# A change to a kernel

A Trainium2 kernel in raw Bass. Each change is traced through the code before it is run; then its result is given, and at the end why.

## The inputs

From the reference program:

~~~python
D_MODEL = 1024
BATCH = 1
SEQ = 512
DEPTH = 2
SSM_GROUP = 16
N_GROUPS = D_MODEL // SSM_GROUP
SSM_STATE = 64
N_HEADS = 16
HEAD_DIM = D_MODEL // N_HEADS
ATTN_DIM = N_HEADS * HEAD_DIM
D_FF = 4 * D_MODEL
Q_BLOCK = 128
N_A_LAYERS = DEPTH // 2
N_B_LAYERS = DEPTH - N_A_LAYERS
RMS_EPS = 1e-6
DT_MIN = 1e-3
DT_MAX = 1e-1
DEPTH_2 = 1
MEM_LEN = 256
DIFF_HEADS = 8
DIFF_HEAD_DIM = 64
DIFF_V_DIM = 2 * DIFF_HEAD_DIM
DIFF_QK_WIDTH = DIFF_HEADS * 2 * DIFF_HEAD_DIM
DIFF_WIDTH = DIFF_HEADS * DIFF_V_DIM
CONV_WIDTH = D_MODEL
CONV_K = 3
MEM_HEADS = 4
MEM_HEAD_DIM = 256
MEM_WIDTH = MEM_HEADS * MEM_HEAD_DIM
N_BRANCH = 3
D_FF_2 = 4 * D_MODEL
NORM_EPS = 1e-6
MASK_VALUE = -1e30
SPLIT_SIZES = (DIFF_QK_WIDTH, DIFF_QK_WIDTH, DIFF_WIDTH, 3 * CONV_WIDTH, MEM_WIDTH, N_BRANCH * D_MODEL)
SPLIT_POINTS = tuple(int(v) for v in np.cumsum(SPLIT_SIZES)[:-1])
PROJ_WIDTH = int(sum(SPLIT_SIZES))
_drawn_inputs = setup_inputs
def setup_inputs(seed=0):
    out = dict(first_inputs(seed))
    for name, value in second_inputs(seed + 1).items():
        if name != "x":
            out[name + "_2"] = value
    return out
def setup_inputs(seed=0):
    import zlib
    import numpy as np
    out = dict(_drawn_inputs(seed))
    spreads = {}
    factors = {'ssm_a_re': 64.0,
     'norm_mem_g_2': 8.0,
     'q_norm_g_2': 6.577,
     'k_norm_g_2': 6.163,
     'lam_k1_2': 2.997,
     'lam_q2_2': 24.141,
     'lam_k2_2': 64.0,
     'subln_g_2': 11.855,
     'mq_norm_g_2': 8.0,
     'mk_norm_g_2': 8.0,
     'norm_mlp_g_2': 3.802}
    for name, (base, spread) in spreads.items():
        noise = np.random.default_rng([zlib.crc32(name.encode()), seed]).standard_normal(out[name].shape)
        drawn = base * np.exp(spread * noise) if base else spread * noise
        out[name] = __import__('jax').numpy.asarray(drawn.astype(out[name].dtype))
    for name, factor in factors.items():
        out[name] = (out[name] * factor).astype(out[name].dtype)
    return out
~~~

## The kernel

This version passes the check below. Parts that the changes do not touch are left out, as marked.

~~~python
import math
from contextlib import ExitStack
import numpy as np
import concourse.bass as bass
from concourse import mybir
F32 = mybir.dt.float32
F32R = mybir.dt.float32r
ACT = mybir.ActivationFunctionType
ALU = mybir.AluOpType
AX = mybir.AxisListType
P = 128
D = 1024
L = 512
KC = D // P
TB = L // P
# ... lines 16 to 32 left out
MH = 4
ML = 256
MB = ML // P
STAGES = [("glu", 16)]
# ... lines 37 to 44 left out
FIRST, COUNT, NSLAB = {}, dict(STAGES), 0
for _n, _c in STAGES:
    FIRST[_n] = NSLAB
    NSLAB += _c
RAW = 4
# ... lines 50 to 54 left out
class Slab:
    def __init__(self, at, idx, it, body):
        self.at, self.idx, self.it, self.body = at, idx, it, body
    def done(self, d=0):
        n = self.at + d + 1
        return n if self.it is None else self.it * self.body + n
    def raw_full(self, d=0):
        n = 16 * ((self.at + d) // RAW + 1)
        return n if self.it is None else self.it * (16 * self.body // RAW) + n
    def chunk(self, per=1):
        n = self.idx // per
        return n if self.it is None else self.it * (self.body // per) + n
class Counts:
    def __init__(self):
        self.n, self.it, self.per = {}, None, {}
    def up(self, sem, by=1):
        self.n[sem] = self.n.get(sem, 0) + by
        return self.now(sem)
    def now(self, sem, d=0):
        n = self.n.get(sem, 0) + d
        return n if self.it is None or not self.per.get(sem) else self.it * self.per[sem] + n
def loop(eng, cnt, times, per):
    before = {s: cnt.n.get(s, 0) for s in per}
    with eng.Fori(0, times) as it:
        cnt.it, cnt.per = it, per
        yield it
        cnt.it, cnt.per = None, {}
# ... lines 82 to 84 left out
def slabs(eng, cnt, name, per, body=4, peel=0):
    first, count = FIRST[name], COUNT[name]
    if first + count == NSLAB:
        peel = count // body
    for s in range(min(peel * body, count)):
        yield Slab(first + s, s, None, 0)
    turns = count // body - peel
    if count % body or turns < 2:
        for s in range(peel * body, count):
            yield Slab(first + s, s, None, 0)
        return
    for it in loop(eng, cnt, turns, per):
        for s in range(body):
            yield Slab(first + peel * body + s, peel * body + s, it, body)
def two_blocks(nc, a):
    ctx = ExitStack()
    base = 16512
    KB = 1024
# ... lines 103 to 110 left out
    XH, XL = at("x_hi", P1 * KB, [KC, L], F32R), at("x_lo", (P1 + 16) * KB, [KC, L], F32R)
    AH, AL = at("a_hi", P2 * KB, [KC, L], F32R), at("a_lo", (P2 + 16) * KB, [KC, L], F32R)
    QH, QL = at("q_hi", P3 * KB, [KC, L], F32R), at("q_lo", (P3 + 16) * KB, [KC, L], F32R)
    KH, KL = at("k_hi", P4 * KB, [KC, L], F32R), at("k_lo", (P4 + 16) * KB, [KC, L], F32R)
    VH2, VL2 = at("v2_hi", P2 * KB, [TB, D], F32R), at("v2_lo", (P2 + 16) * KB, [TB, D], F32R)
    NE = TB * (TB + 1) // 2 * P
# ... lines 117 to 126 left out
    D_E = [at(f"dif_e{i}", (48 + 5 * i) * KB, [NE]) for i in range(2)]
# ... lines 128 to 131 left out
    MXH, MXL = at("mem_xh", (P2 + 8) * KB, [KC, ML], F32R), at("mem_xl", (P2 + 16) * KB, [KC, ML], F32R)
# ... lines 133 to 144 left out
    S = ss("ssm_s", G * NK * 4, [G, NK])
# ... lines 146 to 175 left out
    RB = sm("rms", [L])
    T, T2, SQ, ACC, PSQ = (sm(n, [L]) for n in ("t", "t2", "sq", "acc", "psq"))
    VAL = at("val", (P2 + 28) * KB, [L])
    ident = sm("ident", [P])
    onesd = sm("ones", [P])
    bo64 = sm("ones64", [P])
# ... lines 182 to 190 left out
    MBUF = (T, VAL, at("val2", (P2 + 24) * KB, [L]), at("val3", (P2 + 30) * KB, [L]))
# ... lines 192 to 201 left out
    with ctx:
        LIN = [pb("lin0"), pb("lin1")]
        SCP = ctx.enter_context(nc.psum_tensor("sc", [P, 2 * 512], F32))
# ... lines 205 to 223 left out
        s_used, s_evac = sem("slab_used"), sem("slab_evac")
        s_x, s_hid = sem("x_ready"), sem("hid_ready")
        s_t, s_h = sem("t_ready"), sem("h_ready")
# ... lines 227 to 230 left out
        s_sig, s_sq, s_tp = sem("sig_ready"), sem("square_ready"), sem("transposed")
# ... lines 232 to 235 left out
        s_sc, s_mx, s_e, s_p = sem("scores_done"), sem("max_ready"), sem("exp_ready"), sem("probs_ready")
# ... lines 237 to 258 left out
        def _(sp):
# ... lines 260 to 272 left out
            def z_load(h):
                sp.wait_ge(s_zd[h], 16 * CH)
                sp.dma_start(ZB[:, h * KC // ZP:(h + 1) * KC // ZP, :],
                             a["z"][h * D // ZP:(h + 1) * D // ZP].rearrange("(n p) t -> p n t", p=P)).then_inc(s_zb[h], 16)
# ... lines 277 to 289 left out
            def forget_rows(pair, par):
                h, f = 2 * pair + par, FROW[par]
                sp.wait_ge(s_sc, 3 * (h - 1))
                for r, (dst, src) in enumerate(((FQB, FPH), (FQB, FPL), (FKB, FNH), (FKB, FNL))):
                    sp.dma_start(dst[f + r:f + r + 1, par, :].bitcast(F32), src[h:h + 1, :].bitcast(F32)).then_inc(s_frow[par], 16)
            qkv0 = FIRST["fox_qkv"]
            first, last = (qkv0 + 6) // RAW * RAW, -(-(qkv0 + 30) // RAW) * RAW
# ... lines 297 to 312 left out
        def _(pe):
            c = Counts()
            def linear(sl, xh, xl, cols=L, mid=None, ready=None, mid_at=3):
                b = (sl.at) % 2
                pe.wait_ge(s_lo, sl.done())
                if sl.at >= 2:
                    pe.wait_ge(s_evac, sl.done(-2))
                out = LIN[b][:, 0:cols]
                for k in range(KC):
                    if ready is not None:
                        pe.wait_ge(s_x, ready(k))
                    if k == mid_at and mid is not None:
                        mid()
                    w = slice(k * P, (k + 1) * P)
                    nc.tensor.matmul(out, WH[:, b, w], xh[:, k, 0:cols], start=(k == 0), stop=False)
                    nc.tensor.matmul(out, WH[:, b, w], xl[:, k, 0:cols], start=False, stop=False)
                    last = nc.tensor.matmul(out, WL[:, b, w], xh[:, k, 0:cols], start=False, stop=(k == KC - 1))
                last.then_inc(s_used, 1)
            def mean_square(cols=L, wait=True):
                pe.wait_ge(s_ss, c.up(s_ss))
                nc.tensor.matmul(AUX[:, 0:cols], onesd[:], ACC[:, 0:cols], start=True, stop=True).then_inc(s_ms, 1)
            def chunks(n=KC, per=1):
                x0 = c.now(s_x)
                c.up(s_x, n)
# ... lines 337 to 346 stand in the diff
                pe.wait_ge(s_usq, h + 1)
                for b in range(h * BATCHES // 2, (h + 1) * BATCHES // 2):
                    last = nc.tensor.matmul(AUX[:], bo16, Y[:, b * GB:(b + 1) * GB, :].rearrange("p g k -> p (g k)"),
# ... lines 350 to 405 left out
            stage("glu", QH, QL, ready=chunks())
            def mlp(name):
                ready = chunks()
                hid0 = c.now(s_hid)
                buf = [(AH, AL), (QH, QL)]
                for part in ("up0", "up1", "down0", "up2", "down1", "up3", "down2", "down3"):
                    q = int(part[-1])
                    if part[:-1] == "up":
                        stage(f"{name}.{part}", XH, XL, L, ready, True)
                        ready = None
                    else:
                        pe.wait_ge(s_hid, hid0 + KC * (q + 1))
# ... lines 418 to 424 stand in the diff
                        last = nc.tensor.transpose(TR[0][:, b * P:(b + 1) * P], t[:, b * P:(b + 1) * P], ident[:])
                    last.then_inc(s_tp, 1)
                before = None
                for sl in slabs(pe, c, name, {s_x: 4}, peel=1):
# ... lines 429 to 440 stand in the diff
                for qb in (q for bank in BANKS for q in bank):
                    n = (qb + 1) * P
                    out = CS[qb]
# ... lines 444 to 449 left out
            def causal_transposes(E):
# ... lines 451 to 458 left out
                last.then_inc(s_tp, 1)
            def causal_values(out, vh, vl, ph, pl, cols):
                for kb in range(TB):
# ... lines 462 to 464 left out
                    dst = out[:, kb * P:L]
# ... lines 466 to 475 left out
            def values_turn():
                for b in range(TB):
                    last = nc.tensor.transpose(TR[1][:, b * P:(b + 1) * P], T2[:, b * P:(b + 1) * P], ident[:])
                last.then_inc(s_tp, 1)
            qkv = [Slab(FIRST["fox_qkv"] + i, i, None, 0) for i in range(COUNT["fox_qkv"])]
            def probs_out(pair, par):
# ... lines 482 to 493 left out
                for kb in range(TB):
                    product(kb, True)
                product(TB - 1, False).then_inc(s_o, 1)
            X0 = c.now(s_x)
            early = [Slab(FIRST["fox_o"] + i, i, None, 0) for i in range(2)]
            def fox_o_part(sl, chunks_of):
# ... lines 500 to 503 left out
                for k in chunks_of:
                    pe.wait_ge(s_x, X0 + 2 * (k + 1))
                    w = slice(k * P, (k + 1) * P)
                    nc.tensor.matmul(LIN[b][:], WH[:, b, w], QH[:, k, :], start=(k == 0), stop=False)
                    nc.tensor.matmul(LIN[b][:], WH[:, b, w], QL[:, k, :], start=False, stop=False)
# ... lines 509 to 515 stand in the diff
            pe.wait_ge(s_evac, qkv[2].done())
            values_turn()
            for pair in range(HEADS // 2):
                more = pair + 1 < HEADS // 2
                nxt = qkv[3 * pair + 3:3 * pair + 6]
                if more:
                    linear(nxt[0], XH, XL)
                else:
                    fox_o_part(early[0], range(KC - 1))
                pe.wait_ge(s_e, c.up(s_e, TB))
# ... lines 526 to 529 left out
                if more:
                    linear(nxt[1], AH, AL, mid=lambda: probs_out(pair, 0), mid_at=5)
# ... lines 532 to 537 left out
                if more:
                    linear(nxt[2], AH, AL)
                probs_out(pair, 1)
                pe.wait_ge(s_e, c.up(s_e, TB))
# ... lines 542 to 545 left out
            c.up(s_x, HEADS)
            for sl in early:
                fox_o_part(sl, range(KC - 1, KC))
            for i in range(2, COUNT["fox_o"]):
                linear(Slab(FIRST["fox_o"] + i, i, None, 0), QH, QL)
            mlp("mlp2")
            def final_mean_squares():
# ... lines 553 to 575 stand in the diff
                    for i, qb in enumerate(bank):
                        n, q = (qb + 1) * P, slice(qb * P, (qb + 1) * P)
                        nc.tensor.matmul(CS[qb], QH[rows, h, q], KH[rows, h, 0:n], start=(i == 0), stop=False)
                        nc.tensor.matmul(CS[qb], QH[rows, h, q], KL[rows, h, 0:n], start=False, stop=False)
                        nc.tensor.matmul(CS[qb], QL[rows, h, q], KH[rows, h, 0:n], start=False, stop=False)
                for bank in BANKS:
# ... lines 582 to 593 stand in the diff
                    dif_scores(h + 1, 0)
                linear(Slab(FIRST["conv"] + 3 * h + 2, 3 * h + 2, None, 0), XH, XL)
                pe.wait_ge(s_pl, c.up(s_pl, 3))
                causal_values(TR[0], VH2, VL2, D_PH, D_PL, slice(h * P, (h + 1) * P))
                if h + 1 < DH:
                    pe.wait_ge(s_e, c.up(s_e, TB))
                    dif_scores(h + 1, 1)
                pe.wait_ge(s_sq, c.up(s_sq))
                nc.tensor.matmul(AUX[:], onesd[:], SQ[:], start=True, stop=True).then_inc(s_ms, 1)
            c.up(s_x, 2 * DH)
            def mixed(name, xh, xl):
                for sl in slabs(pe, c, name, {}, peel=1):
                    if sl.idx % 2 == 0:
                        linear(sl, XH, XL)
                    else:
                        if sl.idx == 1:
                            pe.wait_ge(s_x, c.now(s_x))
                        linear(sl, xh, xl)
            mixed("dif_o", QH, QL)
# ... lines 613 to 623 stand in the diff
                    for j in range(2):
                        ch = 2 * h + j
                        nc.tensor.matmul(MS[qb], QH[:, ch, q], MKH[:, ch, :], start=(j == 0), stop=False)
                        nc.tensor.matmul(MS[qb], QH[:, ch, q], MKL[:, ch, :], start=False, stop=False)
# ... lines 628 to 640 stand in the diff
                    for kb in range(MB):
                        last = nc.tensor.transpose(TR[kb][:, qb * P:(qb + 1) * P], M_E[:, qb, kb * P:(kb + 1) * P], ident[:])
# ... lines 643 to 648 stand in the diff
                    cols = slice((2 * h + j) * P, (2 * h + j + 1) * P)
                    for kb in range(MB):
                        nc.tensor.matmul(MO[j][:], MVH[:, kb, cols], M_PH[:, kb, :], start=(kb == 0), stop=False)
                        nc.tensor.matmul(MO[j][:], MVH[:, kb, cols], M_PL[:, kb, :], start=False, stop=False)
                        last = nc.tensor.matmul(MO[j][:], MVL[:, kb, cols], M_PH[:, kb, :], start=False, stop=(kb == MB - 1))
                    last.then_inc(s_o, 1)
            stage("mem_o", QH, QL, ready=chunks())
            stage("merge_o", KH, KL, ready=chunks())
            mlp("mlp3")
        @block.scalar
        def _(act):
# ... lines 660 to 669 left out
            def hi(dst, src, scale=1.0):
                nc.scalar.activation(dst, src, ACT.Copy, scale=scale).then_inc(s_h, 1)
            def root(y, ms, per=D, ready=s_ms):
                act.wait_ge(ready, c.up(ready))
# ... lines 674 to 676 left out
            def root_and_half_square(y, ms, t, per):
                root(y, ms, per)
                act.wait_ge(s_rt, c.now(s_rt))
                nc.scalar.activation(t, y, ACT.Square, scale=0.5 ** 0.5).then_inc(s_rt, 1)
                c.up(s_rt)
            act.dma_start(T2[:, 0:5 * G], a["ssm_s"]).then_inc(s_in[0], 16)
            for dst, name in ((Bre, "b_re"), (Bim, "b_im"), (GR, "gain_r")):
                act.dma_start(dst[:], a[name]).then_inc(s_in[5], 16)
            for dst, name in ((Cre, "c_re"), (Cim, "c_im")):
                act.dma_start(dst[:], a[name]).then_inc(s_in[4], 16)
# ... lines 687 to 708 left out
            act.wait_ge(s_rt, c.now(s_rt))
# ... lines 710 to 776 left out
            def mlp(name, next_gain, squares=False):
                root(RB[:], AUX[:])
                buf = (AH, QH)
                for part in ("up0", "up1", "down0", "up2", "down1", "up3", "down2", "down3"):
                    q = int(part[-1])
                    up = part[:-1] == "up"
                    for sl in slabs(act, c, f"{name}.{part}", {s_t: 4} if up else {}):
                        split_hi(sl)
                        if up:
                            act.wait_ge(s_t, c.up(s_t))
                            hi(row(buf[q % 2], sl.chunk()), T2[:])
                        elif q == QUARTERS - 1 and next_gain:
                            act.wait_ge(s_evac, sl.done())
                            n = sl.chunk()
                            for g, dst in next_gain:
                                hi(row(dst, n), row(R, n), gain(g, n))
                            if squares:
# ... lines 794 to 802 stand in the diff
            split_hi(Slab(FIRST["fox_f"], 0, None, 0))
            act.dma_start(lamv[:], a["lamv"]).then_inc(s_in[3], 16)
            hd = slice(0, HEADS)
            def fox_slab(j):
                return Slab(FIRST["fox_qkv"] + j, j, None, 0)
            def fox_q_hi(j):
                act.wait_ge(s_evac, fox_slab(j).done())
                for par in range(2):
                    hi(FQB[HALF[par], par, :], T[HALF[par], :])
                    nc.scalar.activation(FQA[HALF[par], par, :], T[HALF[par], :], ACT.Copy).then_inc(s_dup, 1)
            def fox_k_hi(j):
                act.wait_ge(s_evac, fox_slab(j).done())
                for par in range(2):
                    hi(FKA[HALF[par], par, :], T[HALF[par], :])
                    nc.scalar.activation(FKA[HALF[1 - par], par, :], T[HALF[par], :], ACT.Copy).then_inc(s_dup, 1)
# ... lines 818 to 826 left out
            def forget_rows(par):
                f = FROW[par]
                for r, (dst, src) in enumerate(((FQB, FPH), (FQB, FPL), (FKB, FNH), (FKB, FNL))):
                    act.dma_start(dst[f + r:f + r + 1, par, :].bitcast(F32), src[par:par + 1, :].bitcast(F32)).then_inc(s_frow[par], 16)
            for par in range(2):
                forget_rows(par)
            def causal_exps(E, comp=0):
                for bank in BANKS:
                    act.wait_ge(s_mx, c.up(s_mx))
                    for qb in bank:
                        nc.scalar.activation(E[:, E_OFF[qb]:E_OFF[qb] + (qb + 1) * P], CS[qb], ACT.Exp, bias=mx[:, comp, qb:qb + 1],
                                             accum_out=sums[:, comp, qb:qb + 1]).then_inc(s_e, 1)
            def causal_hi(dst):
                act.wait_ge(s_tp, c.up(s_tp))
                for bank, n in ((0, L), (1, L), (2, 2 * P)):
                    nc.scalar.activation(dst[:, bank * L:bank * L + n], TR[bank][:, 0:n], ACT.Copy).then_inc(s_ph, 1)
# ... lines 843 to 846 left out
            def fox_out(par, ch):
                act.wait_ge(s_sum, 2 * ch + par + 1)
                nc.scalar.activation(QH[HALF[par], ch, :], ACC[HALF[par], :], ACT.Copy).then_inc(s_oh, 1)
            def fox_v_hi(par):
                act.wait_ge(s_tp, c.up(s_tp))
# ... lines 852 to 858 left out
            for pair in range(HEADS // 2):
# ... lines 860 to 876 left out
                if more:
                    causal_exps(F_E[0])
                    fox_v_hi((pair + 1) % 2)
            def residual_hi(name, g):
                for sl in slabs(act, c, name, {}):
                    split_hi(sl)
                    act.wait_ge(s_evac, sl.done())
                    hi(row(XH, sl.chunk()), row(R, sl.chunk()), gain(g, sl.chunk()))
# ... lines 885 to 887 left out
            residual_hi("fox_o", "mlp1")
            act.wait_ge(s_gfm, 1)
            mlp("mlp2", (("final_mix", XH),), True)
# ... lines 891 to 903 stand in the diff
                        his(i - group)
                    if sl.at != FIRST["dif_q"]:
                        split_hi(sl)
                    if i % group == group - 1:
                        root_and_half_square(ACC[:, 0:cols], AUX[:, 0:cols], T2[:, 0:cols], per)
                    else:
# ... lines 910 to 924 stand in the diff
                split_hi(conv[1])
                causal_hi(D_PH)
                if h + 1 < DH:
                    causal_exps(D_E[0], 0)
                split_hi(conv[2])
                act.wait_ge(s_t, c.up(s_t))
                hi(KH[:, h, :], CY[:, h, :])
                act.wait_ge(s_o, c.up(s_o))
                nc.scalar.activation(T[:], TR[0][:], ACT.Copy).then_inc(s_oh, 1)
                nc.scalar.activation(SQ[:], TR[0][:], ACT.Square).then_inc(s_sq, 1)
                root_and_half_square(ACC[:], AUX[:], T2[:], 2 * HD)
            dif_out(DH - 1)
            def mixed(name, b):
                for sl in slabs(act, c, name, {s_mg: 2}):
                    split_hi(sl)
                    if sl.idx % 2 == 0:
                        act.wait_ge(s_evac, sl.done())
                        nc.scalar.activation(SQ[:], T[:], ACT.Sigmoid, bias=gain(b, sl.chunk(2))).then_inc(s_sig, 1)
                    else:
                        c.up(s_mg)
            act.wait_ge(s_evac, FIRST["conv"] + COUNT["conv"])
            act.wait_ge(s_o, c.now(s_o))
# ... lines 947 to 949 left out
            for n in range(KC):
                hi(MXH[:, n, :], MX[:, n, :], vec["memg"][:, n:n + 1])
            root(MRB[:], AUX[:, 0:ML])
# ... lines 953 to 966 stand in the diff
                for kb in range(MB):
                    nc.scalar.activation(M_PH[:, kb, :], TR[kb][:], ACT.Copy).then_inc(s_ph, 1)
                if h + 1 < MH:
                    mem_exps()
                split_hi(Slab(FIRST["mem_g"] + 2 * h + 1, 2 * h + 1, None, 0))
                for j in range(2):
                    act.wait_ge(s_o, c.up(s_o))
                    nc.scalar.activation(QH[:, 2 * h + j, :], MO[j][:], ACT.Copy).then_inc(s_oh, 1)
            act.wait_ge(s_evac, FIRST["mem_g"] + COUNT["mem_g"])
            for n in range(KC):
                nc.scalar.activation(MG[n][:], MG[n][:], ACT.Sigmoid, bias=gain("bg2", n)).then_inc(s_sig, 1)
            for n in range(KC):
                split_hi(Slab(FIRST["mem_o"] + n, n, None, 0))
                act.wait_ge(s_mg, c.up(s_mg))
                hi(KH[:, n, :], M[:, n, :])
# ... lines 982 to 984 left out
        def _(dve):
# ... lines 986 to 997 left out
            def lo(dst, src, h, ready, scale=1.0):
                dve.wait_ge(s_h, c.up(s_h))
                STT(out=dst, in0=src, scalar=scale, in1=f32(h), op0=ALU.mult, op1=ALU.subtract).then_inc(ready, 1)
# ... lines 1001 to 1006 left out
            def split_read():
                dve.wait_ge(s_x, c.now(s_x))
# ... lines 1009 to 1145 left out
            for sl in slabs(dve, c, "glu", {s_sig: 2, s_t: 2, s_h: 2, s_x: 2}, peel=1):
# ... lines 1147 to 1151 left out
                else:
# ... lines 1153 to 1155 left out
                    TT(T[:], VAL[:], SQ[:], ALU.mult).then_inc(s_evac, 1)
                    dve.wait_ge(s_evac, sl.done())
                    TT(row(R, n), row(R, n), T[:], ALU.add).then_inc(s_t, 1)
# ... lines 1159 to 1161 left out
            def mlp(name, next_gain):
                inv_rms(RB[:], AUX[:])
                hid = ((AH, AL), (QH, QL))
                for part in ("up0", "up1", "down0", "up2", "down1", "up3", "down2", "down3"):
# ... lines 1166 to 1168 left out
                    for sl in slabs(dve, c, f"{name}.{part}", {s_t: 4, s_h: 4, s_hid: 4} if up else {s_h: 4 * len(next_gain), s_x: 4 * len(next_gain)} if last else {}):
                        dve.wait_ge(s_used, sl.done())
                        n = sl.chunk()
                        if up:
                            TT(T[:], LIN[sl.at % 2][:], RB[:], ALU.mult).then_inc(s_evac, 1)
                            dve.wait_ge(s_evac, sl.done())
                            STT(out=T2[:], in0=T[:], scalar=0.0, in1=T[:], op0=ALU.max, op1=ALU.mult).then_inc(s_t, 1)
# ... lines 1176 to 1178 left out
                            lo(row(l, n), T2[:], row(h, n), s_hid)
                        else:
# ... lines 1181 to 1183 left out
                            if last and next_gain:
                                dve.wait_ge(s_evac, sl.done())
                                for g, h, l in next_gain:
# ... lines 1187 to 1197 stand in the diff
            def fox_evac(j, scale):
                sl = Slab(FIRST["fox_qkv"] + j, j, None, 0)
                dve.wait_ge(s_used, sl.done())
                dve.wait_ge(s_qk, c.now(s_qk))
                dve.wait_ge(s_dup, c.now(s_dup))
                STT(out=T[:], in0=LIN[sl.at % 2][:], scalar=scale, in1=RB[:], op0=ALU.mult, op1=ALU.mult).then_inc(s_evac, 1)
            def fox_q_lo():
                for par in range(2):
                    lo(FQA[HALF[1 - par], par, :], T[HALF[par], :], FQB[HALF[par], par, :], s_qk)
                c.up(s_dup, 2)
            def fox_k_lo():
                for par in range(2):
                    lo(FKB[HALF[par], par, :], T[HALF[par], :], FKA[HALF[par], par, :], s_qk)
                c.up(s_dup, 2)
            def fox_weights(j):
                split_lo(Slab(FIRST["fox_qkv"] + j, j, None, 0))
            def fox_value(j):
                sl = Slab(FIRST["fox_qkv"] + j, j, None, 0)
                dve.wait_ge(s_used, sl.done())
                dve.wait_ge(s_vt, c.now(s_vt))
                TT(T2[:], LIN[sl.at % 2][:], RB[:], ALU.mult).then_inc(s_evac, 1)
# ... lines 1219 to 1222 left out
            TT(FZ[hd, :], LIN[f_slab.at % 2][hd, :], RB[hd, :], ALU.mult).then_inc(s_evac, 1)
# ... lines 1224 to 1245 left out
            def causal_max(comp=0):
                for bank in BANKS:
                    dve.wait_ge(s_sc, c.up(s_sc))
                    for qb in bank:
                        i = nc.vector.tensor_reduce(mx[:, comp, qb:qb + 1], CS[qb], axis=AX.X, op=ALU.max, negate=True)
                    i.then_inc(s_mx, 1)
# ... lines 1252 to 1256 left out
            def fox_probs(E):
                dve.wait_ge(s_e, c.up(s_e, TB))
# ... lines 1259 to 1263 left out
            def fox_sum(par):
                dve.wait_ge(s_fold, c.up(s_fold))
                dve.wait_ge(s_x, c.now(s_x))
                TT(ACC[HALF[par], :], TR[0][0:HD, :], FOLD[par][0:HD, :], ALU.add).then_inc(s_sum, 1)
            def fox_out(par, ch):
                dve.wait_ge(s_oh, c.up(s_oh))
                TT(QL[HALF[par], ch, :], ACC[HALF[par], :], f32(QH[HALF[par], ch, :]), ALU.subtract).then_inc(s_x, 1)
# ... lines 1271 to 1320 left out
            TS(col["kg"], col["kg"], -1.0, None, ALU.mult)
            TS(col["sub"], col["sub"], -(1.0 - LAM_INIT) * (2 * HD / D) ** 0.5, None, ALU.mult)
            for n in ("mq0", "mq1", "mk0", "mk1"):
                scale = -(2 * P / D) ** 0.5 * ((2 * P) ** -0.5 if n[1] == "q" else 1.0)
# ... lines 1325 to 1331 left out
            mlp("mlp2", (("final_mix", XH, XL),))
            split_lo(Slab(FIRST["dif_q"], 0, None, 0))
            dve.wait_ge(s_xsum, 1)
            STT(out=SQ[:], in0=ACC[:], scalar=EPS, in1=PSQ[:], op0=ALU.mult, op1=ALU.add).then_inc(s_xcomb, 1)
            inv_root(RB[:], AUX[:], T2[:], EPS * EPS)
# ... lines 1337 to 1348 stand in the diff
                    if i and i % group == 0:
                        los(i - group)
                    if sl.at != FIRST["dif_q"]:
# ... lines 1352 to 1357 stand in the diff
                        s = bufs[(i - group + 1 + j) % len(bufs)][:, 0:cols]
                        STT(out=s, in0=s, scalar=col[gs[j]], in1=ACC[:, 0:cols], op0=ALU.mult, op1=ALU.mult).then_inc(s_t, 1)
# ... lines 1360 to 1369 stand in the diff
                after(TS(rs[:, 1, :], rs[:, 1, :], nlam[:], None, ALU.mult))
                for qb in (q for bank in BANKS for q in bank):
                    s = slice(E_OFF[qb], E_OFF[qb] + (qb + 1) * P)
                    after(TS(D_E[0][:, s], D_E[0][:, s], rs[:, 0, qb:qb + 1], None, ALU.mult))
                    STT(out=D_E[0][:, s], in0=D_E[1][:, s], scalar=rs[:, 1, qb:qb + 1], in1=D_E[0][:, s],
                        op0=ALU.mult, op1=ALU.add).then_inc(s_p, 1)
            def dif_norm():
                minus_inv_rms(ACC[:], AUX[:], L, 2 * HD)
                dve.wait_ge(s_oh, c.up(s_oh))
                STT(out=T[:], in0=T[:], scalar=col["sub"], in1=ACC[:], op0=ALU.mult, op1=ALU.mult).then_inc(s_t, 1)
# ... lines 1380 to 1390 stand in the diff
                dve.wait_ge(s_used, conv[0].done())
                TT(u, LIN[conv[0].at % 2][:], RB[:], ALU.mult).then_inc(s_evac, 1)
                split_lo(conv[0])
                if h:
                    dif_lo(h - 1)
                dve.wait_ge(s_used, conv[1].done())
                dve.wait_ge(s_evac, conv[0].done())
                TT(u, LIN[conv[1].at % 2][:], u, ALU.mult).then_inc(s_evac, 1)
                split_lo(conv[1])
                dve.wait_ge(s_evac, conv[1].done())
                after(TT(u, u, RB[:], ALU.mult))
                causal_lo(D_PH, D_PL)
                if h + 1 < DH:
                    causal_max(0)
# ... lines 1405 to 1407 left out
                dve.wait_ge(s_used, conv[2].done())
                TT(y, LIN[conv[2].at % 2][:], y, ALU.mult).then_inc(s_evac, 1)
                split_lo(conv[2])
                dve.wait_ge(s_evac, conv[2].done())
                TT(y, y, RB[:], ALU.mult).then_inc(s_t, 1)
# ... lines 1413 to 1416 left out
            def mixed(name, first=False):
                per = {s_sig: 2, s_mg: 2}
                for sl in slabs(dve, c, name, per):
                    dve.wait_ge(s_used, sl.done())
                    if sl.idx % 2 == 0:
                        split_read()
                        TT(T[:], LIN[sl.at % 2][:], RB[:], ALU.mult).then_inc(s_evac, 1)
# ... lines 1424 to 1427 left out
                    if first:
# ... lines 1429 to 1433 left out
                    TT(T2[:], LIN[sl.at % 2][:], SQ[:], ALU.mult).then_inc(s_evac, 1)
                    split_lo(sl)
                    dve.wait_ge(s_evac, sl.done())
                    TT(row(M, n), row(M, n), T2[:], ALU.add).then_inc(s_mg, 1)
                    c.up(s_mg)
            mixed("dif_o", first=True)
            for n in range(KC):
                lo(MXL[:, n, :], MX[:, n, :], MXH[:, n, :], s_x, gain("memg", n))
            inv_rms(MRB[:], AUX[:, 0:ML], ML)
# ... lines 1443 to 1449 stand in the diff
                        dve.wait_ge(s_sc, c.up(s_sc))
                    i = nc.vector.tensor_reduce(mx[:, 0, qb:qb + 1], MS[qb], axis=AX.X, op=ALU.max, negate=True)
                    if qb % 2:
                        i.then_inc(s_mx, 1)
            def mem_gate(i):
                sl = Slab(FIRST["mem_g"] + i, i, None, 0)
# ... lines 1456 to 1467 stand in the diff
                for kb in range(MB):
                    dve.wait_ge(s_ph, c.up(s_ph))
                    i = TT(M_PL[:, kb, :], TR[kb][:], f32(M_PH[:, kb, :]), ALU.subtract)
                i.then_inc(s_pl, 1)
                mem_gate(2 * h + 1)
                for j in range(2):
                    dve.wait_ge(s_oh, c.up(s_oh))
                    TT(QL[:, 2 * h + j, :], MO[j][:], f32(QH[:, 2 * h + j, :]), ALU.subtract).then_inc(s_x, 1)
                    c.up(s_x)
            for n in range(KC):
                sl = Slab(FIRST["mem_o"] + n, n, None, 0)
                dve.wait_ge(s_used, sl.done())
                dve.wait_ge(s_sig, c.up(s_sig))
                if n:
                    dve.wait_ge(s_mg, c.now(s_mg))
                TT(T2[:], LIN[sl.at % 2][:], MG[n][:], ALU.mult).then_inc(s_evac, 1)
                split_lo(sl)
                dve.wait_ge(s_evac, sl.done())
                TT(M[:, n, :], M[:, n, :], T2[:], ALU.add).then_inc(s_mg, 1)
# ... lines 1487 to 1493 left out
        def _(pool):
# ... lines 1495 to 1552 left out
            def residual_squares(stage):
                for n in range(KC):
                    pool.wait_ge(s_evac, FIRST[stage] + n + 1)
# ... lines 1556 to 1584 left out
        return np.stack(parts, axis=1).reshape(-1, P, D)
    def mlp(w1, w2):
        up, down = cols(w1), [cols(w2[q * D:(q + 1) * D]) for q in range(QUARTERS)]
# ... lines 1588 to 1646 left out
~~~

## The check

Each version is built for the chip and then run in the instruction-level simulator with its race detector on. The run must end, and the outputs must be finite and agree with the reference within bounds. A version can fail by a data race, a semaphore race, a deadlock, NaN or inf, wrong values, a read of memory that it has not written, or a refusal by the build. The simulator fills memory that was never written with NaN and refuses most reads of bytes that still belong to an earlier tile. The race detector takes semaphore waits and drains, with what follows from them, as order. Queue order serves between TensorE's matmuls and transposes, except in the row-tile case below; on another engine it does not order a compute instruction's write after an earlier compute instruction's read, whatever the distance. It also counts as data races, when nothing orders them, two engines on one PSUM bank and 32-partition quadrant, reads included; two matmuls from different row tiles of one tiling mode into one bank and quadrant; and two Pool instructions in which different Q7 cores both read or both write the same 16 partitions, the cores being counted from each operand's start partition. A wait on an engine's compute instruction covers its earlier compute instructions. Most reads of SBUF or PSUM bytes last written under another tensor's name are refused, padding included.

## Change 1, to the kernel above

~~~diff
--- before.py
+++ after.py
@@ -337,10 +337,13 @@
                 return lambda k: x0 + per * (k + 1)
             def stage(name, xh, xl, cols=L, ready=None, norm=False):
                 first = ready is not None
+                second = None
                 for sl in slabs(pe, c, name, {}, peel=int(first)):
-                    linear(sl, xh, xl, cols, ready=ready if first else None)
-                    if first and norm:
-                        mean_square()
+                    if second is not None:
+                        linear(sl, xh, xl, cols, second, None, 2)
+                    else:
+                        linear(sl, xh, xl, cols, ready=ready if first else None)
+                    second = mean_square if first and norm else None
                     first = False
             pe.wait_ge(s_const, 1)
             for h in range(2):
@@ -418,7 +421,7 @@
                         stage(f"{name}.{part}", *buf[q % 2])
                 c.up(s_hid, KC * QUARTERS)
             mlp("mlp1")
-            def to_keys(name, xh, xl, cols=L, blocks=TB):
+            def to_keys(name, xh, xl, cols=L, blocks=TB, first=None, behind=None):
                 def turn(t, x_seen):
                     pe.wait_ge(s_x, x_seen)
                     for b in range(blocks):
@@ -429,12 +432,16 @@
                     def mid():
                         pe.wait_ge(s_evac, sl.done(-1))
                         turn((T, T2)[(sl.idx + 1) % 2], c.now(s_x, -1))
-                    linear(sl, xh, xl, cols, mid if before else None)
+                    linear(sl, xh, xl, cols, mid if before else first)
+                    if behind is not None and before is None:
+                        behind()
                     before = sl
                     c.up(s_x)
-                pe.wait_ge(s_evac, FIRST[name] + COUNT[name])
-                turn(T2, c.now(s_x, -1))
-            stage("fox_f", AH, AL, L, chunks(2 * KC, 2), True)
+                def last_turn():
+                    pe.wait_ge(s_evac, FIRST[name] + COUNT[name])
+                    turn(T2, c.now(s_x, -1))
+                return last_turn
+            stage("fox_f", AH, AL, L, chunks(2 * KC, 2))
             def prob_place(kb):
                 return [(0, 0, 0), (1, 0, L), (2, 0, 2 * L), (1, 3 * P, L + 3 * P)][kb]
             def causal_scores(par):
@@ -509,7 +516,7 @@
                     last = nc.tensor.matmul(LIN[b][:], WL[:, b, w], QH[:, k, :], start=False, stop=(k == KC - 1))
                 if chunks_of[-1] == KC - 1:
                     last.then_inc(s_used, 1)
-            linear(qkv[0], XH, XL)
+            linear(qkv[0], XH, XL, mid=mean_square, mid_at=1)
             linear(qkv[1], AH, AL)
             linear(qkv[2], AH, AL)
             fox_scores(0)
@@ -553,23 +560,20 @@
                 pe.wait_ge(s_xcomb, 1)
                 nc.tensor.matmul(AUX[:], onesd[:], SQ[:], start=True, stop=True).then_inc(s_ms, 1)
                 nc.tensor.matmul(TR[1][:], onesd[:], ACC[:], start=True, stop=True).then_inc(s_ms, 1)
-            def head_norm(name, ones, xh, xl, cols=L, group=1, ready=None):
+            def head_norm(name, ones, xh, xl, cols=L, group=1, ready=None, first=None, before_last=None):
                 def means(i):
                     pe.wait_ge(s_sq, c.up(s_sq))
                     nc.tensor.matmul(AUX[:, 0:cols], ones[:], SQ[:, 0:cols],
                                      start=i % group == 0, stop=i % group == group - 1).then_inc(s_ms, 1)
                 for i in range(COUNT[name]):
                     late = i == 1 and ready is not None
-                    mid = None if i == 0 else final_mean_squares if late else (lambda: means(i - 1))
+                    mid = first if i == 0 else final_mean_squares if late else (lambda: means(i - 1))
+                    if before_last is not None and i == COUNT[name] - 1:
+                        before_last()
                     linear(Slab(FIRST[name] + i, i, None, 0), xh, xl, cols, mid, None if i else ready)
                     if late:
                         means(0)
-                means(COUNT[name] - 1)
-            head_norm("dif_q", bo64, XH, XL, ready=chunks())
-            head_norm("dif_k", bo64, XH, XL)
-            c.up(s_x, 2 * KC)
-            to_keys("dif_v", XH, XL)
-            pe.wait_ge(s_x, c.now(s_x))
+                return lambda: means(COUNT[name] - 1)
             def dif_scores(h, comp):
                 rows = slice(HD * comp, HD * comp + HD)
                 for bank in BANKS:
@@ -582,12 +586,22 @@
                     for qb in bank:
                         last = nc.tensor.matmul(CS[qb][:, qb * P:(qb + 1) * P], identr[:], maskr[:], start=False, stop=(qb == bank[-1]))
                     last.then_inc(s_sc, 1)
-            dif_scores(0, 0)
-            pe.wait_ge(s_e, c.up(s_e, TB))
-            dif_scores(0, 1)
+            dif_x0 = c.now(s_x)
+            def first_scores():
+                pe.wait_ge(s_x, dif_x0 + 2 * KC + 1)
+                dif_scores(0, 0)
+            def second_scores():
+                pe.wait_ge(s_e, c.up(s_e, TB))
+                dif_scores(0, 1)
+            tail = head_norm("dif_q", bo64, XH, XL, ready=chunks())
+            tail = head_norm("dif_k", bo64, XH, XL, first=tail, before_last=first_scores)
+            c.up(s_x, 2 * KC)
+            tail = to_keys("dif_v", XH, XL, first=tail, behind=second_scores)
             for h in range(DH):
                 for i in range(2):
-                    linear(Slab(FIRST["conv"] + 3 * h + i, 3 * h + i, None, 0), XH, XL)
+                    linear(Slab(FIRST["conv"] + 3 * h + i, 3 * h + i, None, 0), XH, XL, mid=tail if h + i == 0 else None)
+                if h == 0:
+                    pe.wait_ge(s_x, c.now(s_x))
                 causal_transposes(D_E[0])
                 pe.wait_ge(s_e, c.up(s_e, TB))
                 if h + 1 < DH:
@@ -613,11 +627,6 @@
             c.up(s_x, KC)
             mean_square(ML)
             mixed("conv_o", KH, KL)
-            head_norm("mem_k", onesd, MXH, MXL, ML, 2)
-            c.up(s_x, KC)
-            to_keys("mem_v", MXH, MXL, ML, MB)
-            head_norm("mem_q", onesd, XH, XL, L, 2)
-            pe.wait_ge(s_x, c.up(s_x, KC))
             def mem_scores(h):
                 for qb in range(TB):
                     q = slice(qb * P, (qb + 1) * P)
@@ -628,13 +637,21 @@
                         last = nc.tensor.matmul(MS[qb], QL[:, ch, q], MKH[:, ch, :], start=False, stop=(j == 1))
                     if qb % 2:
                         last.then_inc(s_sc, 1)
-            def mem_gate(i):
-                linear(Slab(FIRST["mem_g"] + i, i, None, 0), XH, XL)
-            mem_scores(0)
+            def mem_gate(i, mid=None):
+                linear(Slab(FIRST["mem_g"] + i, i, None, 0), XH, XL, mid=mid)
+            tail = head_norm("mem_k", onesd, MXH, MXL, ML, 2)
+            c.up(s_x, KC)
+            tail = to_keys("mem_v", MXH, MXL, ML, MB, first=tail)
+            mem_x0 = c.now(s_x)
+            def first_mem_scores():
+                pe.wait_ge(s_x, mem_x0 + 2)
+                mem_scores(0)
+            tail = head_norm("mem_q", onesd, XH, XL, L, 2, first=tail, before_last=first_mem_scores)
             for h in range(MH):
-                mem_gate(2 * h)
+                mem_gate(2 * h, tail if h == 0 else None)
                 pe.wait_ge(s_e, c.up(s_e, TB))
                 if h + 1 < MH:
+                    pe.wait_ge(s_x, mem_x0 + 2 * (h + 2))
                     mem_scores(h + 1)
                 for qb in range(TB):
                     pe.wait_ge(s_p, c.up(s_p))
@@ -643,6 +660,8 @@
                 last.then_inc(s_tp, 1)
                 mem_gate(2 * h + 1)
                 pe.wait_ge(s_pl, c.up(s_pl))
+                if h == 0:
+                    pe.wait_ge(s_x, c.up(s_x, KC))
                 if h >= 1:
                     pe.wait_ge(s_x, c.now(s_x, 2 * h))
                 for j in range(2):
@@ -794,9 +813,11 @@
                                 nc.scalar.activation(row(XQ, n), row(R, n), ACT.Square).then_inc(s_xq, 1)
                                 nc.scalar.activation(row(XQG, n), row(R, n), ACT.Square, scale=gain("final", n)).then_inc(s_xq, 1)
             mlp("mlp1", (("mix1", XH), ("kv", AH)))
-            def keys(name, dst, blocks=TB):
-                for sl in slabs(act, c, name, {s_tp: 4}):
+            def keys(name, dst, blocks=TB, behind=None):
+                for sl in slabs(act, c, name, {s_tp: 4}, peel=int(behind is not None)):
                     split_hi(sl)
+                    if behind is not None and sl.idx == 0:
+                        behind()
                     act.wait_ge(s_tp, c.up(s_tp))
                     hi(dst[:, 0:blocks, bass.ds(sl.chunk() * P, P)], TR[0][:, 0:blocks * P].rearrange("p (b d) -> p b d", b=blocks))
             root(RB[:], AUX[:])
@@ -891,13 +912,15 @@
             split_hi(Slab(FIRST["dif_q"], 0, None, 0))
             root(RB[:], AUX[:], None)
             root(PSQ[:], TR[1][:])
-            def head_norm(name, dst, bufs, cols=L, group=1, per=D):
+            def head_norm(name, dst, bufs, cols=L, group=1, per=D, before_last=None):
                 def his(first):
                     for i in range(first, first + group):
                         act.wait_ge(s_t, c.up(s_t))
                         hi(dst[:, i, :], bufs[i % len(bufs)][:, 0:cols])
                 for i in range(COUNT[name]):
                     sl = Slab(FIRST[name] + i, i, None, 0)
+                    if before_last is not None and i == COUNT[name] - 1:
+                        before_last()
                     act.wait_ge(s_evac, sl.done())
                     nc.scalar.activation(SQ[:, 0:cols], bufs[i % len(bufs)][:, 0:cols], ACT.Square).then_inc(s_sq, 1)
                     if i and i % group == 0:
@@ -910,15 +933,15 @@
                         act.wait_ge(s_ms, c.up(s_ms))
                 his(COUNT[name] - group)
             head_norm("dif_q", QH, (T, VAL))
-            head_norm("dif_k", KH, (T, VAL))
-            keys("dif_v", VH2)
+            head_norm("dif_k", KH, (T, VAL), before_last=lambda: causal_exps(D_E[0], 0))
+            keys("dif_v", VH2, behind=lambda: causal_exps(D_E[1], 1))
             def dif_out(n):
                 act.wait_ge(s_t, c.up(s_t))
                 hi(QH[:, n, :], T[:])
-            causal_exps(D_E[0], 0)
             for h in range(DH):
                 conv = [Slab(FIRST["conv"] + 3 * h + i, 3 * h + i, None, 0) for i in range(3)]
-                causal_exps(D_E[1], 1)
+                if h:
+                    causal_exps(D_E[1], 1)
                 if h:
                     dif_out(h - 1)
                 split_hi(conv[0])
@@ -953,14 +976,13 @@
             mixed("conv_o", "bg1")
             head_norm("mem_k", MKH, MBUF, ML, 2, 2 * P)
             keys("mem_v", MVH, MB)
-            head_norm("mem_q", QH, MBUF, L, 2, 2 * P)
             def mem_exps():
                 for qb in range(TB):
                     if qb % 2 == 0:
                         act.wait_ge(s_mx, c.up(s_mx))
                     nc.scalar.activation(M_E[:, qb, :], MS[qb], ACT.Exp,
                                          bias=mx[:, 0, qb:qb + 1], accum_out=sums[:, 0, qb:qb + 1]).then_inc(s_e, 1)
-            mem_exps()
+            head_norm("mem_q", QH, MBUF, L, 2, 2 * P, mem_exps)
             for h in range(MH):
                 split_hi(Slab(FIRST["mem_g"] + 2 * h, 2 * h, None, 0))
                 act.wait_ge(s_tp, c.up(s_tp))
@@ -1187,11 +1209,13 @@
                                     lo(row(l, n), row(R, n), row(h, n), s_x, gain(g, n))
                 dve.wait_ge(s_evac, FIRST[name + ".down3"] + KC)
             mlp("mlp1", (("mix1", XH, XL), ("kv", AH, AL)))
-            def keys(name, rb, h, l, cols=L, blocks=TB):
-                for sl in slabs(dve, c, name, {s_h: 4, s_x: 4}):
+            def keys(name, rb, h, l, cols=L, blocks=TB, behind=None):
+                for sl in slabs(dve, c, name, {s_h: 4, s_x: 4}, peel=int(behind is not None)):
                     dve.wait_ge(s_used, sl.done())
                     TT((T, T2)[sl.idx % 2][:, 0:cols], LIN[sl.at % 2][:, 0:cols], rb, ALU.mult).then_inc(s_evac, 1)
                     split_lo(sl)
+                    if behind is not None and sl.idx == 0:
+                        behind()
                     s = bass.ds(sl.chunk() * P, P)
                     lo(l[:, 0:blocks, s], TR[0][:, 0:cols].rearrange("p (b d) -> p b d", b=blocks), h[:, 0:blocks, s], s_x)
             inv_rms(RB[:], AUX[:])
@@ -1337,12 +1361,14 @@
             resid_root = c.up(s_rt)
             def norm_resid(n):
                 STT(out=R[:, n, :], in0=R[:, n, :], scalar=gain("final", n), in1=PSQ[:], op0=ALU.mult, op1=ALU.mult).then_inc(s_rnorm, 1)
-            def head_norm(name, rb, gs, h, l, bufs, cols=L, group=1, per=D):
+            def head_norm(name, rb, gs, h, l, bufs, cols=L, group=1, per=D, before_last=None, in_last=None):
                 def los(first):
                     for i in range(first, first + group):
                         lo(l[:, i, :], bufs[i % len(bufs)][:, 0:cols], h[:, i, :], s_x)
                 for i in range(COUNT[name]):
                     sl = Slab(FIRST[name] + i, i, None, 0)
+                    if before_last is not None and i == COUNT[name] - 1:
+                        before_last()
                     dve.wait_ge(s_used, sl.done())
                     split_read()
                     TT(bufs[i % len(bufs)][:, 0:cols], LIN[sl.at % 2][:, 0:cols], rb, ALU.mult).then_inc(s_evac, 1)
@@ -1352,6 +1378,8 @@
                         split_lo(sl)
                     if i % group < group - 1:
                         continue
+                    if in_last is not None and i == COUNT[name] - 1:
+                        in_last()
                     minus_inv_rms(ACC[:, 0:cols], AUX[:, 0:cols], cols, per)
                     dve.wait_ge(s_evac, sl.done())
                     for j in range(group):
@@ -1360,10 +1388,10 @@
                         c.up(s_t)
                 los(COUNT[name] - group)
             head_norm("dif_q", RB[:], ["qg"], QH, QL, (T, VAL))
-            head_norm("dif_k", RB[:], ["kg"], KH, KL, (T, VAL))
+            head_norm("dif_k", RB[:], ["kg"], KH, KL, (T, VAL), before_last=causal_max)
             dve.wait_ge(s_rt, resid_root)
             refine(PSQ[:], TR[1][:], T2[:], EPS)
-            keys("dif_v", RB[:], VH2, VL2)
+            keys("dif_v", RB[:], VH2, VL2, behind=lambda: causal_max(1))
             def dif_probs():
                 dve.wait_ge(s_e, c.up(s_e, 2 * TB))
                 after(nc.vector.reciprocal(rs[:], sums[:]))
@@ -1380,11 +1408,10 @@
                 c.up(s_t)
             def dif_lo(n):
                 lo(QL[:, n, :], T[:], QH[:, n, :], s_x)
-            causal_max(0)
             for h in range(DH):
                 conv = [Slab(FIRST["conv"] + 3 * h + i, 3 * h + i, None, 0) for i in range(3)]
-                causal_max(1)
                 if h:
+                    causal_max(1)
                     dif_norm()
                 dif_probs()
                 u, y = CU[:, h, :], CY[:, h, :]
@@ -1443,7 +1470,6 @@
             mixed("conv_o")
             head_norm("mem_k", MRB[:], ["mk0", "mk1"], MKH, MKL, MBUF, ML, 2, 2 * P)
             keys("mem_v", MRB[:], MVH, MVL, ML, MB)
-            head_norm("mem_q", RB[:], ["mq0", "mq1"], QH, QL, MBUF, L, 2, 2 * P)
             def mem_max():
                 for qb in range(TB):
                     if qb % 2 == 0:
@@ -1456,12 +1482,15 @@
                 dve.wait_ge(s_used, sl.done())
                 TT(MG[i][:], LIN[sl.at % 2][:], RB[:], ALU.mult).then_inc(s_evac, 1)
                 split_lo(sl)
-            mem_max()
-            for h in range(MH):
+            def mem_probs():
                 dve.wait_ge(s_e, c.up(s_e, TB))
                 after(nc.vector.reciprocal(rs[:, 0, :], sums[:, 0, :]))
                 for qb in range(TB):
                     TS(M_E[:, qb, :], M_E[:, qb, :], rs[:, 0, qb:qb + 1], None, ALU.mult).then_inc(s_p, 1)
+            head_norm("mem_q", RB[:], ["mq0", "mq1"], QH, QL, MBUF, L, 2, 2 * P, mem_max, mem_probs)
+            for h in range(MH):
+                if h:
+                    mem_probs()
                 mem_gate(2 * h)
                 if h + 1 < MH:
                     mem_max()
~~~

### Trace

1. Hunks in order.
- PE `stage`: the norm's `mean_square` (AUX, `s_ss`, `s_ms`) moves into the second slab's linear, before k=2.
- PE `to_keys`: gains `first` and `behind`, and returns the last turn (T2 to TR[0], `s_tp`) as a closure.
- fox_f loses its norm; `linear(qkv[0])` takes it before k=1.
- PE `head_norm`: last `means` returned as a closure; `before_last` added.
- `dif_scores(0,0)` (CS, `s_sc`) goes before dif_k slab 7 and `dif_scores(0,1)` after dif_v slab 0. The `s_x` wait moves to conv h=0.
- PE mem: `mem_scores(0)` before mem_q slab 7; waits at `mem_x0 + 2*(h+2)`; the KC wait comes after `s_pl`.
- ACT: `keys` with `behind`, exps before slab 7, both comps early, `mem_exps` early.
- DVE: the matching `causal_max`, `mem_max` and `mem_probs` moves.

2. `stage`. For mlp up0 (8 slabs, peel 1) slabs 0-3 are unrolled: slab 0 sets `second`, slab 1 runs it at k=2, then `second` is None before any loop. Question: can slab 1 start while ACT and DVE sit in `root(RB[:], AUX[:])` and `inv_rms`, before they reach this stage's splits? `linear` waits `s_lo >= at+1`, so slab 1's weights must be split earlier. The bodies of `split_hi`/`split_lo` are left out. DVE calls `split_lo(sl)` after `s_used >= sl.done()`, which frees exactly WH/WL[at%2], the buffer of slab at+2. A split for at+1 would leave the two buffers useless. With at+2, slab 1's weights come from the previous stage's last slab, which both engines pass before the root. `s_evac` at done(-2) is also the previous stage's last slab. No cycle under that reading, which is inferred rather than printed.

3. fox_f has one slab here, and ACT runs `root(RB)` before `split_hi(fox_f,0)`. qkv[0]'s weights come from mlp1's last slab under the same reading, and its evac wait is for that slab too. `mean_square` runs at k=1; DVE then reaches fox_f's evacuation and its split, which feeds qkv[1]. This closes as step 2 does.

4. `head_norm` tails. dif_q's `means(7)` runs in linear(dif_k 0) at k=3. DVE step 7 does evac, `los(6)`, `split_lo`, then `minus_inv_rms`; linear(dif_k 0) needs only the step-6 split and evac. `s_sq` 8 comes from ACT's Square after evac 7. AUX reuse: Square 7 follows DVE's evac 7, which follows its AUX read for slab 6, so the write is ordered after both readers.

5. `first_scores`. `dif_x0` is taken before `chunks()`. mlp2's XL gives +8, dif_q's `los` +8, and dif_k's `los(0)` +1, so the total is 17 = `2*KC+1`. `los(0)` runs at DVE step 1 and PE waits before linear 7, so the wait is met. QH/KH chunk 0 were written by ACT before `lo` passed `s_h`, and head 0 reads only chunk 0. DVE step 6 needs `means(6)`, issued in linear 7 after the scores. PE does not wait for the max, so it gets there. DVE then runs `causal_max`, ACT runs its exps before waiting evac 7, and there is no loop.

6. Do CS banks touch AUX or TR[1]? TR[1] holds the final mean squares until `refine(PSQ[:], TR[1][:], ...)`, after dif_k. The layout is left out. In the conv loop `dif_scores(h+1,0)` follows `causal_transposes` with no wait on their readers, so CS must be apart from TR[0..2]. AUX's mean is written after `dif_scores(h+1,1)` and before its exps, so CS is apart from AUX. LIN runs alongside CS as well. The early scores then disturb neither TR[1] nor AUX. The PSUM page of the Trainium skill makes bank and quadrant the unit of collision; these are different banks.

7. dif_v. Counts: PE `s_e` +4 in `second_scores`, then +4 in conv h=0, as before. DVE's `dif_probs` takes +8. `behind` runs on ACT and DVE after their slab-0 split; peel=1 leaves one turn, `turns < 2`, so all eight slabs unroll and `c.up` is not inside a loop. PE after linear(dif_v 0) waits the comp-0 exps, which ACT issued before waiting evac of dif_k 7. Those exps follow the comp-0 max, so CS may be rewritten. Linear(dif_v 1) then gives `s_tp`. No cycle.

8. Does VL2 meet VAL? VAL sits at P2+28, on VL2's row 3. DVE's `los(7)` reads VAL before its own `keys` and raises the `s_x` that PE's first turn waits for, and VL2's first `lo` waits `s_h` from an ACT hi issued after that turn and after `his(7)`. The new max and exps use neither. D_E[0] and D_E[1] lie at 48 to 58 KiB. They are now written one stage earlier; which other tensors lie there is in lines left out. The printed mlp2 squares XQ are consumed before RB, through `s_xsum`, `s_xcomb` and `s_ms`.

9. Last turn of dif_v in linear(conv 0). `c.now(s_x,-1)` is evaluated late, but nothing raises `s_x` in between: base+7, as before. It waits the evac of dif_v 7, which DVE issues before `lo(7)`; conv 1's weights come from `split_lo` of dif_v 7, also before it. `pe.wait_ge(s_x, c.now(s_x))` at h=0 asks base+8, so ACT and DVE have read TR[0], and VH2/VL2 are whole, before `causal_transposes`. T2 has no writer before that turn: conv's `root_and_half_square` comes much later.

10. mem_v tail. T2's next writer is ACT at mem_q i=1, after `means(1)` in linear 2; the turn is in linear 0, earlier on PE, and the `s_ms` wait covers it. T is rewritten by DVE at mem_q 0 only after its `lo` for slab 6, which followed that turn. Closed.

11. mem_q. `mem_x0 + 2` is `los(0)`'s pair at DVE step 2. Step 7 on DVE: `mem_max`, evac, `split_lo`, `mem_probs` (waits `s_e`), then the norm. ACT runs `mem_exps` before waiting evac 7, so `s_e` does not depend on the norm. `means(6)` is in linear 7, `means(7)` in linear(mem_g 0), whose weights come from step 6. ACT's count takes both. h=0 waits +4, met at step 4; h=1 waits +6, met at step 6; h=2 waits +8, after `los(6)`. Each `mem_scores(h+1)` reads chunks 2h+2 and 2h+3, which is what was waited for.

12. MO at h=0 may lie in AUX. The new `pe.wait_ge(s_x, c.up(s_x, KC))` after `s_pl` puts the first MO write behind `los(6)`, hence behind both AUX reads. Later counts equal the old ones, `now + 2h`. ACT's QH[:, 0:2] write follows `s_o`, and PE read those chunks earlier. TR[0]/TR[1] transposes wait `s_p`, issued by DVE after mem_v's reads. M_E's address is left out; its earlier write is the remaining open overlap.

13. Nothing printed gives a cycle, an unordered access or a wrong count. The riskiest new access is `dif_scores(0, 0)` reading chunk 0 while dif_k is still in work, closed by `pe.wait_ge(s_x, dif_x0 + 2 * KC + 1)`. The remaining doubts are the split distance and the unseen addresses of D_E and M_E neighbours. The forecast is a pass.

Verdict before the run: it passes the check (chance of passing: 82 in 100).

### Result

The version passed the check. It also gave the right result on a Trainium2 chip.

## Why change 1 passed

A near version failed with a data race:

~~~text
PsumBankConflict: PSUM bank conflict (core 0): DVE READ(sc) and the earlier Activation READ(sc) both use PSUM bank 3, partitions 0-31, and nothing orders them: the earlier instruction is Activation instruction #737 and engine DVE is only synchronized with Activation instructions through #736.
Prior Instruction I-12110 : ACT Activation wait:S[max_ready]>=52 out=[dt.float32@dif_e1_79_set+768:[[1280, 128], [1, 512]], dt.float32@sums_142_set+7:[[8, 128], [1, 1]]] in=[dt.float32@sc_set+512:[[1024, 128], [1, 512]], dt.float32@mx_141_set+7:[[8, 128], [1, 1]], 1, 0] func=ActivationFunctionType.Exp  update:S[exp_ready]++1
[cut]
~~~

From that version to this one:

~~~diff
--- before.py
+++ after.py
@@ -815,5 +815,5 @@
             mlp("mlp1", (("mix1", XH), ("kv", AH)))
             def keys(name, dst, blocks=TB, behind=None):
-                for sl in slabs(act, c, name, {s_tp: 4}):
+                for sl in slabs(act, c, name, {s_tp: 4}, peel=int(behind is not None)):
                     split_hi(sl)
                     if behind is not None and sl.idx == 0:
@@ -1211,5 +1211,5 @@
             mlp("mlp1", (("mix1", XH, XL), ("kv", AH, AL)))
             def keys(name, rb, h, l, cols=L, blocks=TB, behind=None):
-                for sl in slabs(dve, c, name, {s_h: 4, s_x: 4}):
+                for sl in slabs(dve, c, name, {s_h: 4, s_x: 4}, peel=int(behind is not None)):
                     dve.wait_ge(s_used, sl.done())
                     TT((T, T2)[sl.idx % 2][:, 0:cols], LIN[sl.at % 2][:, 0:cols], rb, ALU.mult).then_inc(s_evac, 1)
~~~

The fragile place is `behind()` inside `keys`, guarded only by `sl.idx == 0`. `slabs` builds a `Fori` body once. With `peel=0` and eight slabs of body 4 there are two turns, and the body's first Slab has `idx` 0, so `behind()` would be emitted in the loop and run again at slab 4.

The line that prevents it is `peel=int(behind is not None)`, in both the ACT and the DVE `keys`. It yields slabs 0 to 3 unrolled, leaves `turns = 1`, and `turns < 2` unrolls the rest. `causal_exps(D_E[1], 1)` and `causal_max(1)` then run once, matching PE's single `second_scores`.

The near version lacks exactly these two peels. Its message names an Exp into `dif_e1` with `mx`+7, which is comp 1, qb 3, waiting on the fixed value `max_ready>=52`. `s_mx` and `s_sc` are not in the loop's `per`, so on the second turn both waits are already met. The DVE read of `sc` is then likely the second turn's max, unordered with the exps: DVE knows ACT only through #736, and the exp is #737. The message gives the bank conflict between two readers, and the PSUM page agrees that reads against reads collide.

The early scores are held by `pe.wait_ge(s_x, dif_x0 + 2 * KC + 1)` and by PE's `s_e` wait before `dif_scores(0, 1)`.

The trace in hindsight. The forecast was right. Step 7 decided it: "peel=1 leaves one turn, `turns < 2`, so all eight slabs unroll". It tied this to `c.up` only and did not say that `behind()` itself would run twice; step 13 then ranked another access as riskiest.

Recounted: 8+8+1 = 17 for `s_x`; +4, +6, +8 for the mem scores; D_E at 48 to 58 KiB.

Left-out lines or guesses carried step 2 (split distance, on which step 3 leans), step 6 (bank layout), step 8 (neighbours of D_E) and step 12 (MO perhaps in AUX, M_E's address). The pass settles that none of these fails in the simulator; the correct chip run is separate evidence for the result there.

To carry over. When a one-time callback is put into a slab generator that may emit a hardware loop, check that the slab it is tied to is peeled on every engine that runs it, because `sl.idx == 0` is decided when the body is built and not on each turn.
